# RMS-norm square sums at the end of each feed-forward block: engine split, scratch ring for the squares, and the column reduction

A Trainium2 kernel in Tile, reviewed for correctness before it was run.

## The reference

~~~python
import jax, jax.numpy as jnp
from jax import lax
import numpy as np
D_MODEL = 1024
BATCH = 1
SEQ = 1024
DEPTH = 2
DEC_BATCH = 8
DEC_SEQ = 4
PAST_LEN = 2048
PAGE_SIZE = 128
N_HEADS = 16
N_KV_HEADS = 4
HEAD_DIM = 64
GROUP = N_HEADS // N_KV_HEADS
WINDOW = 128
BLOCK = WINDOW
D_RNN = D_MODEL
N_LRU_BLOCKS = 4
LRU_BLOCK = D_RNN // N_LRU_BLOCKS
CONV_WIDTH = 4
LRU_C = 8.0
D_FF = -(-8 * D_MODEL // (3 * 256)) * 256
N_ATTN_LAYERS = (DEPTH + 1) // 2
N_REC_LAYERS = DEPTH // 2
EPS = 1e-6
NEG_INF = -1e30
kernel_name = "hybrid_swa_sink_rglru_decoder_step"
def rms_norm(x, g):
    xf = x.astype(jnp.float32)
    y = xf * lax.rsqrt(jnp.mean(xf * xf, axis=-1, keepdims=True) + EPS)
    return (y * g.astype(jnp.float32)).astype(x.dtype)
def alibi_slopes():
    return 2.0 ** (-8.0 * jnp.arange(1, N_HEADS + 1, dtype=jnp.float32) / N_HEADS)
def qkv_proj(h, w_qkv):
    B, T, _ = h.shape
    qkv = h @ w_qkv
    q = qkv[..., :N_HEADS * HEAD_DIM].reshape(B, T, N_KV_HEADS, GROUP, HEAD_DIM)
    k = qkv[..., N_HEADS * HEAD_DIM:(N_HEADS + N_KV_HEADS) * HEAD_DIM].reshape(B, T, N_KV_HEADS, HEAD_DIM)
    v = qkv[..., (N_HEADS + N_KV_HEADS) * HEAD_DIM:].reshape(B, T, N_KV_HEADS, HEAD_DIM)
    return q, k, v
def sink_attend(q, k, v, dist, valid, sinks):
    s = jnp.einsum('...qkgd,...skd->...kgqs', q, k, preferred_element_type=jnp.float32) * (HEAD_DIM ** -0.5)
    slopes = alibi_slopes().reshape(N_KV_HEADS, GROUP, 1, 1)
    s = jnp.where(valid, s - slopes * dist.astype(jnp.float32), NEG_INF)
    sink = jnp.broadcast_to(sinks.astype(jnp.float32).reshape(N_KV_HEADS, GROUP, 1, 1), s.shape[:-1] + (1,))
    p = jax.nn.softmax(jnp.concatenate([s, sink], axis=-1), axis=-1)[..., :-1]
    return jnp.einsum('...kgqs,...skd->...qkgd', p.astype(v.dtype), v)
def swa_prompt(h, w_qkv, w_o, sinks):
    B, S, _ = h.shape
    nb = S // BLOCK
    q, k, v = qkv_proj(h, w_qkv)
    qb = q.reshape(B, nb, BLOCK, N_KV_HEADS, GROUP, HEAD_DIM)
    kb = k.reshape(B, nb, BLOCK, N_KV_HEADS, HEAD_DIM)
    vb = v.reshape(B, nb, BLOCK, N_KV_HEADS, HEAD_DIM)
    zk = jnp.zeros_like(kb[:, :1])
    kk = jnp.concatenate([jnp.concatenate([zk, kb[:, :-1]], axis=1), kb], axis=2)
    vv = jnp.concatenate([jnp.concatenate([zk, vb[:, :-1]], axis=1), vb], axis=2)
    qi = jnp.arange(BLOCK)[:, None]
    si = jnp.arange(2 * BLOCK)[None, :]
    dist = qi - si + BLOCK
    band = (dist >= 0) & (dist <= WINDOW)
    key_pos = jnp.arange(nb)[:, None, None] * BLOCK - BLOCK + si
    valid = (band[None] & (key_pos >= 0))[:, None, None]
    o = sink_attend(qb, kk, vv, dist, valid, sinks)
    y = o.reshape(B, S, N_HEADS * HEAD_DIM) @ w_o
    return y, k[:, S - WINDOW:], v[:, S - WINDOW:]
def swa_sample(h, cache_k, cache_v, w_qkv, w_o, sinks):
    B, T, _ = h.shape
    q, k, v = qkv_proj(h, w_qkv)
    kk = jnp.concatenate([cache_k.astype(k.dtype), k], axis=1)
    vv = jnp.concatenate([cache_v.astype(v.dtype), v], axis=1)
    qi = jnp.arange(T)[:, None]
    si = jnp.arange(WINDOW + T)[None, :]
    dist = qi - si + WINDOW
    valid = (dist >= 0) & (dist <= WINDOW)
    o = sink_attend(q, kk, vv, dist, valid, sinks)
    y = o.reshape(B, T, N_HEADS * HEAD_DIM) @ w_o
    return y, kk[:, T:], vv[:, T:]
def lru_combine(left, right):
    a1, b1 = left
    a2, b2 = right
    return a1 * a2, a2 * b1 + b2
def recurrent_block(h, conv_state, h0, w_in, conv_w, conv_b, w_rg, b_rg, w_ig, b_ig, lam, w_out):
    B, T, _ = h.shape
    gate, xb = jnp.split(h @ w_in, 2, axis=-1)
    xp = jnp.concatenate([conv_state.astype(xb.dtype), xb], axis=1)
    xc = sum((xp[:, j:j + T] * conv_w[j] for j in range(CONV_WIDTH)), conv_b)
    xr = xc.reshape(B, T, N_LRU_BLOCKS, LRU_BLOCK)
    r = jax.nn.sigmoid(jnp.einsum('btnc,ncd->btnd', xr, w_rg) + b_rg.reshape(N_LRU_BLOCKS, LRU_BLOCK)).reshape(B, T, D_RNN)
    i = jax.nn.sigmoid(jnp.einsum('btnc,ncd->btnd', xr, w_ig) + b_ig.reshape(N_LRU_BLOCKS, LRU_BLOCK)).reshape(B, T, D_RNN)
    log_a = -LRU_C * r.astype(jnp.float32) * jax.nn.softplus(-lam.astype(jnp.float32))
    a = jnp.exp(log_a)
    b = jnp.sqrt(-jnp.expm1(2.0 * log_a)) * (i * xc).astype(jnp.float32)
    b = b.at[:, 0].add(a[:, 0] * h0.astype(jnp.float32))
    _, hs = lax.associative_scan(lru_combine, (a, b), axis=1)
    y = (hs.astype(h.dtype) * jax.nn.gelu(gate)) @ w_out
    return y, xp[:, T:], hs[:, -1]
def swiglu(h, w_in, w_out):
    g, u = jnp.split(h @ w_in, 2, axis=-1)
    return (jax.nn.silu(g) * u) @ w_out
def setup_inputs(seed: int = 0) -> dict:
    key = jax.random.key(seed)
    ks = jax.random.split(key, 24)
    f32 = jnp.float32
    nrm = lambda k, shape, s: jax.random.normal(k, shape, f32) * s
    qkv_w = (N_HEADS + 2 * N_KV_HEADS) * HEAD_DIM
    u = jax.random.uniform(ks[20], (N_REC_LAYERS, D_RNN), f32, minval=0.9, maxval=0.999)
    a_base = u ** (1.0 / LRU_C)
    return {
        "x_prompt": nrm(ks[0], (BATCH, SEQ, D_MODEL), 1.0),
        "x_sample": nrm(ks[1], (DEC_BATCH, DEC_SEQ, D_MODEL), 1.0),
        "cache_k": nrm(ks[2], (N_ATTN_LAYERS, DEC_BATCH, WINDOW, N_KV_HEADS, HEAD_DIM), 1.0),
        "cache_v": nrm(ks[3], (N_ATTN_LAYERS, DEC_BATCH, WINDOW, N_KV_HEADS, HEAD_DIM), 1.0),
        "state_conv": nrm(ks[4], (N_REC_LAYERS, DEC_BATCH, CONV_WIDTH - 1, D_RNN), 1.0),
        "state_h": nrm(ks[5], (N_REC_LAYERS, DEC_BATCH, D_RNN), 0.5),
        "attn_norm": 1.0 + nrm(ks[6], (N_ATTN_LAYERS, D_MODEL), 0.02),
        "w_qkv": nrm(ks[7], (N_ATTN_LAYERS, D_MODEL, qkv_w), D_MODEL ** -0.5),
        "w_attn_out": nrm(ks[8], (N_ATTN_LAYERS, N_HEADS * HEAD_DIM, D_MODEL), (N_HEADS * HEAD_DIM) ** -0.5),
        "attn_sinks": nrm(ks[9], (N_ATTN_LAYERS, N_HEADS), 1.0),
        "rec_norm": 1.0 + nrm(ks[10], (N_REC_LAYERS, D_MODEL), 0.02),
        "w_rec_in": nrm(ks[11], (N_REC_LAYERS, D_MODEL, 2 * D_RNN), D_MODEL ** -0.5),
        "conv_w": nrm(ks[12], (N_REC_LAYERS, CONV_WIDTH, D_RNN), CONV_WIDTH ** -0.5),
        "conv_b": nrm(ks[13], (N_REC_LAYERS, D_RNN), 0.1),
        "w_rgate": nrm(ks[14], (N_REC_LAYERS, N_LRU_BLOCKS, LRU_BLOCK, LRU_BLOCK), LRU_BLOCK ** -0.5),
        "b_rgate": nrm(ks[15], (N_REC_LAYERS, D_RNN), 0.1),
        "w_igate": nrm(ks[16], (N_REC_LAYERS, N_LRU_BLOCKS, LRU_BLOCK, LRU_BLOCK), LRU_BLOCK ** -0.5),
        "b_igate": nrm(ks[17], (N_REC_LAYERS, D_RNN), 0.1),
        "lru_lambda": jnp.log(a_base) - jnp.log1p(-a_base),
        "w_rec_out": nrm(ks[18], (N_REC_LAYERS, D_RNN, D_MODEL), D_RNN ** -0.5),
        "ffn_norm": 1.0 + nrm(ks[19], (DEPTH, D_MODEL), 0.02),
        "w_ffn_in": nrm(ks[21], (DEPTH, D_MODEL, 2 * D_FF), D_MODEL ** -0.5),
        "w_ffn_out": nrm(ks[22], (DEPTH, D_FF, D_MODEL), D_FF ** -0.5),
        "final_norm": 1.0 + nrm(ks[23], (D_MODEL,), 0.02),
    }
def reference(x_prompt, x_sample, cache_k, cache_v, state_conv, state_h, attn_norm, w_qkv, w_attn_out, attn_sinks, rec_norm, w_rec_in, conv_w, conv_b, w_rgate, b_rgate, w_igate, b_igate, lru_lambda, w_rec_out, ffn_norm, w_ffn_in, w_ffn_out, final_norm):
    xp, xs = x_prompt, x_sample
    nk_p, nv_p, nk_s, nv_s = [], [], [], []
    nc_p, nh_p, nc_s, nh_s = [], [], [], []
    for layer in range(DEPTH):
        j = layer // 2
        if layer % 2 == 0:
            yp, kp, vp = swa_prompt(rms_norm(xp, attn_norm[j]), w_qkv[j], w_attn_out[j], attn_sinks[j])
            ys, ks_, vs_ = swa_sample(rms_norm(xs, attn_norm[j]), cache_k[j], cache_v[j], w_qkv[j], w_attn_out[j], attn_sinks[j])
            nk_p.append(kp); nv_p.append(vp); nk_s.append(ks_); nv_s.append(vs_)
        else:
            rec_w = (w_rec_in[j], conv_w[j], conv_b[j], w_rgate[j], b_rgate[j], w_igate[j], b_igate[j], lru_lambda[j], w_rec_out[j])
            zc = jnp.zeros((xp.shape[0], CONV_WIDTH - 1, D_RNN), xp.dtype)
            zh = jnp.zeros((xp.shape[0], D_RNN), jnp.float32)
            yp, cp, hp = recurrent_block(rms_norm(xp, rec_norm[j]), zc, zh, *rec_w)
            ys, cs, hs = recurrent_block(rms_norm(xs, rec_norm[j]), state_conv[j], state_h[j], *rec_w)
            nc_p.append(cp); nh_p.append(hp); nc_s.append(cs); nh_s.append(hs)
        xp = xp + yp
        xs = xs + ys
        xp = xp + swiglu(rms_norm(xp, ffn_norm[layer]), w_ffn_in[layer], w_ffn_out[layer])
        xs = xs + swiglu(rms_norm(xs, ffn_norm[layer]), w_ffn_in[layer], w_ffn_out[layer])
    y_prompt = rms_norm(xp, final_norm)
    y_sample = rms_norm(xs, final_norm)
    return (y_prompt, y_sample, jnp.stack(nk_p), jnp.stack(nv_p), jnp.stack(nk_s), jnp.stack(nv_s), jnp.stack(nc_p), jnp.stack(nh_p), jnp.stack(nc_s), jnp.stack(nh_s))
_drawn_inputs = setup_inputs
def setup_inputs(seed=0):
    import zlib
    import numpy as np
    out = dict(_drawn_inputs(seed))
    spreads = {}
    factors = {'attn_norm': 2.724,
     'rec_norm': 7.824,
     'b_rgate': 2.717,
     'ffn_norm': 2.865,
     'final_norm': 24.272,
     'b_igate': 4.093}
    for name, (base, spread) in spreads.items():
        noise = np.random.default_rng([zlib.crc32(name.encode()), seed]).standard_normal(out[name].shape)
        drawn = base * np.exp(spread * noise) if base else spread * noise
        out[name] = __import__('jax').numpy.asarray(drawn.astype(out[name].dtype))
    for name, factor in factors.items():
        out[name] = (out[name] * factor).astype(out[name].dtype)
    return out
~~~

## The kernel before

This version passed the check below.

Parts that the change does not touch are left out, as marked.

~~~python
from contextlib import ExitStack
import concourse.bass as bass
import concourse.tile as tile
from concourse import mybir
F32 = mybir.dt.float32
F32R = mybir.dt.float32r
AF = mybir.ActivationFunctionType
OP = mybir.AluOpType
PSUM = bass.MemoryType.PSUM
P = 128
D = 1024
KB = D // P
FF = 2816
NF = FF // P
HD = 64
NH = 16
NKV = 4
SEQ = 1024
NB = SEQ // P
DB, DS = 8, 4
NS = DB * DS
EPS = 1e-6
BIG = -1e33
OFF = [0, 384, 768]
WID = [384, 384, 288]
NT = 3
NV = 6
VW = 192
NRAW = 2
NSLOT = 18
MAN = {mybir.EngineType.PE, mybir.EngineType.SP}
WMAX = 384
WARM = 20
NP0 = 1
PRI = 60
NSH = 4
POOLED = [(), (5, 7), (2, 5)]
VEC = {}
_o = 0
for _n, _w in (("attn_norm", 8), ("ffn0", 8), ("rec_norm", 8), ("ffn1", 8), ("final", 8),
               ("cw0", 8), ("cw1", 8), ("cw2", 8), ("cw3", 8), ("cb", 8), ("brg", 8), ("big", 8),
               ("lam", 8), ("sc", 192), ("sh", 64)):
    VEC[_n] = _o
    _o += _w
NVEC = _o
GAP = None
QSC, DIST, SSINK = 0, 8, 264
NCONST = 264
class Slots:
    def __init__(self, names):
        self.free = list(names)
    def get(self):
        return self.free.pop(0)
    def put(self, s):
        self.free.append(s)
class Weight:
    def __init__(self, src, ext=False):
        self.src, self.ext, self.t, self.slot, self.raw = src, ext, None, None, None
    def prep(self, k, early=False):
        nc = k.nc
        ok = [s for s in k.wslots.free if self.ext or s[0] is k.gw]
        if not ok:
            return False
        self.slot = ok[0]
        k.wslots.free.remove(self.slot)
        raw = self.raw = k.gw.tile([P, 1024], F32, name=k.nm("raw"), tag="raw", bufs=NRAW)
        nc.sync.dma_start(raw, self.src)
        self.t = self.slot[0].tile([P, 2, 1024], F32R, name=k.nm("w"), tag=self.slot[1])
# ... lines 69 to 71 left out
        else:
            nc.vector.tensor_tensor(self.t[:, 1, :], raw, self.t[:, 0, :].bitcast(F32), OP.subtract)
        return True
    def free(self, k):
        k.wslots.put(self.slot)
class Sums:
    def __init__(self, pair):
        self.pair, self.t, self.slots = pair, None, None
    def prep(self, k):
        nc = k.nc
        if len(k.wslots.free) < 2:
            return False
        self.slots = [k.wslots.get(), k.wslots.get()]
        tt = nc.vector.tensor_tensor
        g, u = (w.raw for w in self.pair)
        c, d = self.t = [s[0].tile([P, 2, 1024], F32R, name=k.nm("w"), tag=s[1]) for s in self.slots]
# ... lines 88 to 95 left out
        tt(d[:, 1, :], g, d[:, 0, :].bitcast(F32), OP.subtract)
        return True
    def free(self, k):
        for s in self.slots:
            k.wslots.put(s)
class Part:
    def __init__(self):
        self.t, self.slot = None, None
    def fill(self, k, raw):
        nc, pin = k.nc, k.tc.keep_in_program_order if k.pinned else lambda x: x
        self.slot = k.wslots.get()
        self.t = self.slot[0].tile([P, 2, 1024], F32R, name=k.nm("w"), tag=self.slot[1])
        pin(nc.scalar.activation(self.t[:, 0, :], raw, AF.Copy))
        pin(nc.vector.tensor_tensor(self.t[:, 1, :], raw, self.t[:, 0, :].bitcast(F32), OP.subtract))
    def free(self, k):
        k.wslots.put(self.slot)
class Mixed:
    def __init__(self, src):
        self.src, self.w, self.s = src, Part(), Part()
    def load(self, k):
        self.raw = k.gw.tile([P, 1024], F32, name=k.nm("raw"), tag="raw", bufs=NRAW)
        k.nc.sync.dma_start(self.raw, self.src)
    def parts(self, k):
        self.w.fill(k, self.raw)
        a, b, c, d = (self.raw[:, i * 256:(i + 1) * 256] for i in range(4))
        tt = k.nc.gpsimd.tensor_tensor
        tt(d, c, d, OP.add)
        tt(c, a, c, OP.subtract)
# ... lines 124 to 135 left out
class Gate:
    def __init__(self):
        self.t, self.open = None, False
    def prep(self, k):
        return self.open
class Operand:
    def __init__(self, src, W, slots):
        self.src, self.W, self.slots, self.t, self.slot = src, W, slots, None, None
    def prep(self, k):
        ok = [x for x in self.slots if x[1].free]
        if not ok:
            return False
        self.pool, self.home = ok[0]
        self.slot = self.home.get()
        t = self.pool().tile([P, 2, 2, WMAX], F32, name=k.nm("o"), tag=self.slot)
# ... lines 151 to 161 left out
def merge(main, *sides):
    out, pos = [], [0] * len(sides)
    n = max(len(main), 1)
    for i, it in enumerate(main):
        out.append(it)
        for k, s in enumerate(sides):
            to = len(s) * (i + 1) // n
            while pos[k] < to:
                pos[k] += 1
                if s[pos[k] - 1] is GAP and i < n - 1:
                    break
                if s[pos[k] - 1] is not GAP:
                    out.append(s[pos[k] - 1])
    return out
def weave(main, rounds):
# ... lines 177 to 180 left out
    for i, (before, after) in enumerate(rounds):
        to = total * (i + 1) // n
        out += before
        while pos < len(main) and (done < to or i == n - 1 or not isinstance(main[pos], Item)):
            done += isinstance(main[pos], Item)
            out.append(main[pos])
# ... lines 187 to 189 left out
class Kern:
    def __init__(self, tc, I, O):
        self.tc, self.nc, self.I, self.O = tc, tc.nc, I, O
        self.uid = 0
    def nm(self, s):
        self.uid += 1
        return f"{s}_{self.uid}"
    def act_tile(self, shape, dt, name):
        s = self.slots.get()
        return self.gp.tile(shape, dt, name=self.nm(name), tag=s), s
    def freeall(self, xs):
        for x in xs:
            self.slots.put(x[1])
    def bank(self, kind="mm"):
        return self.psp.tile([P, 512], F32, name=self.nm(kind), tag=kind, bufs=self.psb[kind])
    def tmp(self, shape, tag, dt=F32, bufs=2):
        return self.tp.tile(shape, dt, name=self.nm(tag), tag=tag, bufs=bufs)
    def prep_next(self, early=True):
        assert self.todo.pop(0).prep(self, early)
    def early_lows(self):
        for i in range(2):
            w, raw = self.early[i]
            for h in range(2):
                c = slice(h * 512, h * 512 + 512)
                self.nc.gpsimd.tensor_tensor(w[:, 1, c], raw[:, c], w[:, 0, c].bitcast(F32), OP.subtract)
    def drive(self, items):
        need = [w for it in items if isinstance(it, Item) for w in it.order]
        todo = self.todo = []
        for w in need:
            if w not in todo:
                todo.append(w)
        for it in items:
            if it is GAP:
                continue
            if not isinstance(it, Item):
                it()
            else:
                while any(w.t is None for w in it.needs):
                    assert todo.pop(0).prep(self)
                post = it.fn(*[w.t for w in it.needs])
                for w in it.frees:
                    w.free(self)
                while todo and todo[0].prep(self):
                    todo.pop(0)
                for f in it.mid:
                    f()
                if post:
                    post()
    def mm3(self, out, wh, wl, xh, xl, first, last, more=False):
        mm = lambda *a, **k: self.nc.tensor.matmul(*a, skip_group_check=more, **k)
        mm(out, wh, xh, start=first, stop=False)
        mm(out, wh, xl, start=False, stop=False)
        mm(out, wl, xh, start=False, stop=last)
    def proj(self, w, xs, W):
        ps = self.bank()
        for kb in range(KB):
            self.proj_part(ps, w, xs, W, kb)
        return ps
    def proj_item(self, w, xs, W, fin):
        box = []
        def part(t, h):
            if h == 0:
                box.append(self.bank())
            for kb in range(4 * h, 4 * h + 4):
                self.proj_part(box[0], t, xs(), W, kb)
            if h:
                return fin(box.pop())
        it = Item(lambda t: part(t, 0) or part(t, 1), [w])
        it.halves = [Item(lambda t: part(t, 0), [w], []), Item(lambda t: part(t, 1), [w])]
        return it
    def proj_part(self, ps, w, xs, W, kb):
        x = xs[kb // 2][0]
        c = kb % 2
        self.mm3(ps[:, :W], w[:, 0, kb * P:(kb + 1) * P], w[:, 1, kb * P:(kb + 1) * P],
                 x[:, c, 0, :W], x[:, c, 1, :W], kb == 0, kb == KB - 1)
    def xview(self, t, kb):
        return self.xt[t][kb // 4][0][:, kb % 4, :WID[t]]
    def split(self, hi, lo, src, scale=None):
        nc = self.nc
        if scale is None:
            nc.scalar.activation(hi, src, AF.Copy)
            nc.vector.tensor_tensor(lo, src, hi.bitcast(F32), OP.subtract)
        else:
            nc.scalar.activation(hi, src, AF.Copy, scale=scale)
            nc.vector.scalar_tensor_tensor(lo, src, scale, hi.bitcast(F32), op0=OP.mult, op1=OP.subtract)
    def square(self, t, kb):
        nc = self.nc
        W = WID[t]
        if t not in self.acc:
            self.acc[t] = self.gt.tile([P, WMAX], F32, name=self.nm("acc"), tag="acc", bufs=2)
            if W < WMAX:
                nc.gpsimd.memset(self.acc[t][:, W:WMAX], 0.0)
            nc.scalar.activation(self.acc[t][:, :W], self.xview(t, kb), AF.Square)
        else:
            sq = self.gt.tile([P, WMAX], F32, name=self.nm("sq"), tag="xs", bufs=2)
            nc.scalar.activation(sq[:, :W], self.xview(t, kb), AF.Square)
            nc.vector.tensor_tensor(self.acc[t][:, :W], self.acc[t][:, :W], sq[:, :W], OP.add)
    def rms(self, t):
        nc = self.nc
        mm = nc.tensor.matmul
        ps = self.bank()
        for b in range(3):
            mm(ps[:, WMAX + b:WMAX + b + 1], self.acc[t][:, b * P:(b + 1) * P], self.ones[:, 0:1], start=True, stop=True)
        del self.acc[t]
        col = self.gt.tile([P, 2, 3], F32, name=self.nm("rc"), tag="rc", bufs=2)
        with self.tc.high_priority(PRI):
            nc.vector.tensor_scalar(col[:, 0, :], ps[:, WMAX:WMAX + 3], 1.0 / D, EPS, op0=OP.mult, op1=OP.add)
            nc.gpsimd.tensor_tensor(col[:, 1, :], col[:, 0, :], self.mhalf, OP.pow)
        self.col[t] = col
    def spread(self, t, direct):
        nc = self.nc
        W = WID[t]
        mm = nc.tensor.matmul
        ps = self.bank()
        for b in range(3):
            o, n = b * P, min(P, W - b * P)
            mm(ps[:, o:o + n], self.col[t][:, 1, b:b + 1].to_broadcast([P, P]), self.ident[:, :n], start=True, stop=True)
        self.rp[t] = ps
        if direct:
            self.rs[t] = ps
            return
        rs = self.gt.tile([P, WMAX], F32, name=self.nm("rs"), tag="rs", bufs=2)
# ... lines 312 to 315 left out
    def norm_steps(self, t, gname, drop=False, direct=False):
        nc = self.nc
        W = WID[t]
# ... lines 319 to 324 left out
        def apply(kb):
            if kb == 0:
                self.xn[t] = []
            if kb % 2 == 0:
                self.xn[t].append(self.act_tile([P, 2, 2, WMAX], F32R, "xn"))
            o = self.xn[t][-1][0]
            x = self.xview(t, kb)
            y = x if aside else self.gt.tile([P, WMAX], F32, name=self.nm("xs"), tag="xs", bufs=2)[:, :W]
            nc.vector.scalar_tensor_tensor(y, x, self.gcol(gname, kb), self.rs[t][:, :W], op0=OP.mult, op1=OP.mult)
            self.split(o[:, kb % 2, 0, :W], o[:, kb % 2, 1, :W], y)
            if (drop or aside and t == 2) and kb % 4 == 3:
                self.freeall([self.xt[t][kb // 4]])
        return [GAP, start, GAP, lambda: self.spread(t, direct)] + [lambda kb=kb: apply(kb) for kb in range(KB)]
    def lead_norm(self, kb):
        if kb == 0:
            self.xn[0] = []
        if kb % 2 == 0:
            self.xn[0].append(self.act_tile([P, 2, 2, WMAX], F32R, "xn"))
        o = self.xn[0][-1][0]
        self.split(o[:, kb % 2, 0, :], o[:, kb % 2, 1, :], self.xview(0, kb), self.gcol("attn_norm", kb))
    def lead_square(self, kb):
        self.square(0, kb)
        if kb % 4 == 3:
            self.freeall([self.xt[0][kb // 4]])
    def load_x(self, t):
        self.xt[t] = [self.act_tile([P, 4, WMAX], F32, "x") for _ in range(2)]
        for kb in range(0, KB, 2):
            self.x_piece(t, kb, 2)
    def x_piece(self, t, kb, n):
        self.nc.sync.dma_start(self.xt[t][kb // 4][0][:, kb % 4:kb % 4 + n, :WID[t]], self.I[f"x{t}"][:, kb:kb + n, :])
    def first_norm(self, t):
        return [lambda: self.load_x(t)] + [lambda kb=kb: self.square(t, kb) for kb in range(KB)] + \
            self.norm_steps(t, "attn_norm", drop=True)
    def qkv_items(self, t):
        nc = self.nc
        W = WID[t]
        PW = 384 if t < 2 else 256
        nblk = PW // P
        def scaled(ps, g=1.0):
            y = self.gt.tile([P, WMAX], F32, name=self.nm("xs"), tag="xs", bufs=2)
# ... lines 365 to 382 left out
        def v_item(w0, w1, b):
            wv = (w0, w1)
            n = P if b < nblk else NS
            ps = self.bank("mm" if t else "s")
            for kb in range(KB):
                x = self.xn[t][kb // 2][0]
# ... lines 389 to 392 left out
                xl = x[:, c, 1, b * P:b * P + n]
                mm = nc.tensor.matmul
                mm(ps[:n, :256], xh, wvh, start=kb == 0, stop=False)
                mm(ps[:n, :256], xh, wvl, start=False, stop=False)
                mm(ps[:n, :256], xl, wvh, start=False, stop=kb == KB - 1)
            if t == 0 and b == 0:
                self.rms(t)
            if t == 0 and b == 1:
                self.spread(t, False)
                for f in self.kposts:
                    f()
            def post():
                if b < nblk:
                    i = OFF[t] // P + b
                    src = ps
                    if t == 0:
                        src = self.gt.tile([P, WMAX], F32, name=self.nm("xs"), tag="xs", bufs=2)
# ... lines 410 to 447 left out
    def att_rounds(self, t):
# ... lines 449 to 452 left out
        def scores(u):
# ... lines 454 to 458 left out
            N = nk * P
# ... lines 460 to 477 left out
        def soft_(u):
            jobs, nk, i, p, hp = st[u]
            N = nk * P
# ... lines 481 to 498 left out
        def scale_(u):
            s, sm, nk, i = st[u]
            N = nk * P
# ... lines 502 to 553 left out
    def sample_rounds(self, rounds, first):
        nc, tc = self.nc, self.tc
        mm = nc.tensor.matmul
        SK = 2 * P + 8
# ... lines 558 to 627 left out
    def out_fin(self, ps, t, m, src, last=KB - 1):
        W = WID[t]
# ... lines 630 to 637 left out
    def attn_phase(self):
        nc, tc = self.nc, self.tc
        st = ExitStack()
        def enter():
            pool = lambda n, **k: st.enter_context(tc.tile_pool(name=n, bufs=1, **k))
# ... lines 643 to 646 left out
            self.kT = [kv.tile([P, 2, SEQ], F32R, name=f"kT{p}") for p in range(2)]
            self.V = kv.tile([P, NV, 2, 2 * VW], F32R, name="V")
            nc.gpsimd.memset(self.V.rearrange("p n k (a b) -> p (n k a) b", a=2)[:, :, 64:128].bitcast(F32), 0.0)
            self.k32 = kv.tile([P, 2, P + NS], F32, name="k32")
            self.v32 = kv.tile([P, 256], F32, name="v32")
            self.vs32 = kv.tile([NS, 256], F32, name="vs32")
            self.sbias = kv.tile([P, 2 * P + 8], F32, name="sbias")
            self.qs = kv.tile([P, 2, 4, 4, 8], F32, name="qs")
            self.as32 = kv.tile([P, 2, 4, 4, 8], F32, name="as32")
            self.cst = kv.tile([P, NCONST], F32, name="cst")
            self.sink = kv.tile([P, NH], F32, name="sink")
            self.ssink = kv.tile([P, 1], F32, name="ssink")
# ... lines 659 to 684 left out
        L = [enter, lead, warm, self.prep_next] + piece[:NP0] + [self.prep_next] + piece[NP0:]
        L += [lambda kb=kb: self.lead_norm(kb) for kb in range(KB)] + [self.early_lows]
        L += [lambda: self.prep_next(False), head] + [lambda kb=kb: self.lead_square(kb) for kb in range(KB)]
        L += merge(self.qkv_items(0), [consts] + f1)
        L += weave(merge(self.qkv_items(1), self.first_norm(2)), self.att_rounds(0))
# ... lines 690 to 695 left out
    def ffn_phase(self, l, before, after):
        nc, tc = self.nc, self.tc
        I = self.I
        st = ExitStack()
        hs = Slots([f"h{i}" for i in range(6)])
        T, HD_, OD = {}, {}, {}
        n0, n1 = after
        pools = [(lambda: self.hp, hs), (lambda: self.gp, self.slots)]
        NCH = (NF - 2) // 4
        KEEP = ("b11", "b21", "b22", "t1", "t2", "t3", "t4")
        NPL = 2
        tt = nc.vector.tensor_tensor
        def enter():
            pool = lambda n, **k: st.enter_context(tc.tile_pool(name=f"{n}{l}", bufs=1, **k))
# ... lines 710 to 713 left out
            for t in range(NT):
                HD_[t] = dp.tile([P, 2, 2, WID[t]], F32, name=self.nm("hd"), tag=f"hd{t}")
            for c in range(NCH):
                for i in KEEP:
                    OD[c, i] = dp.tile([P, 2, 2, WMAX], F32, name=self.nm("od"), tag=f"od{c}{i}")
                for i in range(2):
                    OD[c, i] = dp.tile([P, 2, 2, WID[2]], F32, name=self.nm("od"), tag=f"od{c}{i}")
            if l == 0:
                self.psp = self.late.enter_context(tc.tile_pool(name="ps", bufs=1, space=PSUM))
                self.psb = {"mm": 8}
            for i in range(3):
                self.wslots.put((wp, f"x{i}"))
# ... lines 726 to 732 left out
        def keep(dst, src):
            W = src.shape[-1]
            T["n"] = T.get("n", 0) + 1
            hi = self.tmp([P, WMAX], "hi", bufs=1) if T["n"] % 2 else \
                self.gt.tile([P, WMAX], F32, name=self.nm("hi"), tag="xs", bufs=2)
# ... lines 738 to 742 left out
        def keep_pair(f, h0, h1):
            c, j, half = place(f)
            g = lambda tag: self.gt.tile([P, WMAX], F32, name=self.nm("t"), tag=tag, bufs=2)
            od = lambda i: OD[c, i][:, j]
            if half == 0:
                st1 = T["even"] = (g("acc"), h1)
                tt(st1[0], h1, h0, OP.subtract)
                keep(od("b11"), h0)
                return
            t1, b12 = T.pop("even")
            t2, t4 = g("rs"), g("acc")
            tt(t2, h1, t1, OP.subtract)
            tt(b12, h1, b12, OP.subtract)
# ... lines 756 to 758 left out
        def h_in(wg, wu, f, t, mid=(), last=False):
            W = WID[t]
# ... lines 761 to 764 left out
            if last:
                self.freeall(self.xn[t])
            def post():
                sg = self.tmp([P, WMAX], "sg")
# ... lines 769 to 773 left out
        def put(i, j, y):
            if j == 0:
                T[i] = []
            if j % 2 == 0:
                if i == 4:
                    T[i].append((self.act_tile([P, 2, 2, WMAX], F32R, "T"), self.slots))
                else:
                    s = hs.get()
                    T[i].append(((self.hp.tile([P, 2, 2, WMAX], F32R, name=self.nm("T"), tag=s), s), hs))
            o = T[i][-1][0][0]
            self.split(o[:, j % 2, 0, :], o[:, j % 2, 1, :], y)
        def sums(j):
            y11, y12, y21, y22 = (self.xview(t, kb) for t, kb in ((0, j), (1, j), (0, j + 4), (1, j + 4)))
            tt(y11, y12, y11, OP.subtract)
            put(1, j, y11)
            tt(y12, y22, y12, OP.subtract)
            put(3, j, y12)
            tt(y22, y22, y11, OP.subtract)
            put(2, j, y22)
            tt(y21, y21, y22, OP.subtract)
            put(4, j, y21)
            if j == 3:
                self.freeall(self.xt[0] + self.xt[1])
        def reload(i):
            for t in range(NT):
                if i == 0:
                    self.xt[t] = []
                self.xt[t].append(self.act_tile([P, 4, WMAX], F32, "x"))
                nc.sync.dma_start(self.xt[t][i][0][:, :, :WID[t]], self.xd[t][:, 4 * i:4 * i + 4, :])
        def seven(wg, wu, ws, f):
            wc, wd = ws
            B11, B21, B22 = self.xn[0][:2], self.xn[0][2:], self.xn[1][2:]
            Tx = {i: [x[0] for x in T[i]] for i in (1, 2, 3, 4)}
            def prod(ps, w, half, xs, first):
                for j in range(4):
                    x = xs[j // 2][0][:, j % 2]
                    c = slice(half * 512 + j * P, half * 512 + (j + 1) * P)
                    self.mm3(ps[:, :WMAX], w[:, 0, c], w[:, 1, c], x[:, 0, :], x[:, 1, :], first and j == 0, j == 3, not first)
            A, B, Dk = self.bank(), self.bank(), self.bank()
            p7, u2 = small(f"e{2 * (f % 2)}"), small(f"e{2 * (f % 2) + 1}")
            sg = self.tmp([P, WMAX], "sg")
            prod(A, wg, 0, B11, True)
            nc.scalar.activation(sg, A[:, :WMAX], AF.Copy)
            prod(Dk, wc, 0, Tx[3], True)
            nc.scalar.activation(p7, Dk[:, :WMAX], AF.Copy)
            prod(A, wd, 0, Tx[2], False)
            nc.scalar.activation(u2, A[:, :WMAX], AF.Copy)
            prod(B, wg, 1, B21, True)
            tt(sg, B[:, :WMAX], sg, OP.add)
            nc.scalar.activation(sg, sg, AF.Silu)
            prod(A, wc, 1, Tx[1], False)
            tt(p7, A[:, :WMAX], p7, OP.add)
            prod(Dk, wu, 1, Tx[4], False)
            tt(u2, Dk[:, :WMAX], u2, OP.add)
            prod(A, wd, 1, B22, False)
            if f == NF - 1:
                self.freeall(self.xn[0] + self.xn[1][2:])
                for i in (1, 2, 3, 4):
                    for x, s in T[i]:
                        s.put(x[1])
            def post():
                g1 = self.gt.tile([P, WMAX], F32, name=self.nm("xs"), tag="xs", bufs=2)
# ... lines 836 to 840 left out
        def add(t, m, ps):
            x = self.xview(t, m)
            tc.keep_in_program_order(tt(x, ps[:, :WID[t]], x, OP.add))
        def h_out(w0, w1, h, t, steps):
            W = WID[t]
            ws = (w0, w1)
            for m in range(KB):
                ps = self.bank()
                for c in range(2):
                    self.mm3(ps[:, :W], ws[c][:, 0, m * P:(m + 1) * P], ws[c][:, 1, m * P:(m + 1) * P],
                             h[:, c, 0, :W], h[:, c, 1, :W], c == 0, c == 1)
                x = self.xview(t, m)
                with tc.high_priority(PRI):
                    tt(x, ps[:, :W], x, OP.add)
                if l == 1 or t < 2:
                    with tc.high_priority(PRI if t == 2 else 0):
                        self.square(t, m)
                for fn in steps.get(m, ()):
                    fn()
        def plain(w, hh, m):
            W = WID[2]
            ps = self.bank()
            for j in range(2):
                for half in range(2):
                    c = slice((m % 2 * 2 + half) * 256 + j * P, (m % 2 * 2 + half) * 256 + (j + 1) * P)
                    self.mm3(ps[:, :W], w[:, 0, c], w[:, 1, c], hh[j][:, half, 0, :W], hh[j][:, half, 1, :W],
                             j + half == 0, j + half == 2)
            add(2, m, ps)
        def unit(w, ws, o, mp, steps):
            b11, t3, b21, t2, h0, h1, t4, t1, b22 = o
            m0, m1 = 2 * mp, 2 * mp + 1
            def prod(ps, w, q, x, first):
                for j in range(2):
                    c = slice(q * 256 + j * P, q * 256 + (j + 1) * P)
                    self.mm3(ps[:, :WMAX], w[:, 0, c], w[:, 1, c], x[:, j, 0, :], x[:, j, 1, :],
                             first and j == 0, j == 1, not first)
            A, B, Dk = self.bank(), self.bank(), self.bank()
            prod(A, w, 0, b11, True)
            add(0, m0, A)
            prod(Dk, ws, 2, t3, True)
            add(1, m1, Dk)
            prod(B, w, 1, b21, True)
            add(0, m0, B)
            steps[0]()
            prod(A, ws, 0, t2, False)
            add(0, m1, A)
            steps[1]()
            plain(w, (h0, h1), m0)
            prod(Dk, w, 3, t4, False)
            add(0, m1, Dk)
            prod(A, ws, 3, t1, False)
            add(1, m1, A)
            plain(w, (h0, h1), m1)
            prod(A, ws, 1, b22, False)
            add(1, m0, A)
        def pair(f):
            return [Weight(I[f"wg{l}"][f], True), Weight(I[f"wu{l}"][f], True)]
        def ins(f, mid=((), (), ())):
            w = pair(f)
# ... lines 900 to 905 left out
        def second():
            O = [[Operand(lambda c=c, i=i: OD[c, i], WMAX if isinstance(i, str) else WID[2], pools)
                  for i in ("b11", "t3", "b21", "t2", 0, 1, "t4", "t1", "b22")] for c in range(NCH)]
            M = [Mixed(I[f"wz{l}"][c, mp]) for c in range(NCH) for mp in range(4)]
            n = len(M)
            M += [Whole(I[f"wd{l}"][k]) for k in range(2)]
            H = [Operand(lambda t=t: HD_[t], WID[t], pools) for t in range(NT)]
            gate = Gate()
            def do(u, what):
                if u < len(M):
                    getattr(M[u], what)(self)
            def fetch(c, i, j):
                for o in O[c][i:j]:
                    assert o.prep(self)
            def pin(on):
                self.pinned = on
            lead = [[lambda: reload(0), lambda: fetch(0, 0, 3)], [lambda: do(0, "load")],
                    [lambda: do(0, "parts"), lambda: do(0, "sums"), lambda: do(1, "load")],
                    [lambda: fetch(0, 3, 9), lambda: reload(1)], [lambda: do(1, "parts"), lambda: do(2, "load")],
                    [lambda: pin(True)], [lambda: pin(False)]]
            items = []
            for u in range(n):
                c, mp = divmod(u, 4)
                def s0(u=u, c=c, mp=mp):
                    if mp < 3 and c + 1 < NCH:
                        fetch(c + 1, 3 * mp, 3 * mp + 3)
                    if mp < 3 and c + 1 == NCH:
                        assert H[mp].prep(self)
                    do(u + 1, "sums")
                    do(u + 3, "load")
                    gate.open = u == n - 1
                st = (s0, lambda u=u: do(u + 2, "parts"))
                p = [M[u].w, M[u].s]
                items.append(Item(lambda a, b, *y, mp=mp, st=st: unit(a, b, y, mp, st), p + O[c],
                                  p + (O[c] if mp == 3 else []), [gate]))
            w = [x.w for x in M[n:]]
            steps = [{}, {2: n0[1:2], 5: n0[3:4]}, {1: n1[1:2], 4: n1[3:4]}]
            last = [Item(lambda a, b, h, t=t: h_out(a, b, h, t, steps[t]), w + [H[t]],
                         (w if t == 2 else []) + [H[t]], [gate]) for t in range(NT)]
            return lead, items, last
        L = [enter]
        a = ins(0, (before[1], (), ()))
        b = ins(1, (before[3], (), ()))
        s = [lambda j=j: sums(j) for j in range(4)]
        L += before[0] + [a[0]] + before[2] + [b[0]] + before[4] + s[:2] + [a[1]] + s[2:] + [b[1]]
        L += [lambda: self.freeall(self.xn[1][:2]), a[2], b[2]]
        lead, units, p = second()
        for f in range(NPL, NF - 2):
            L += blocks(f)
        y, z = blocks(NF - 2), blocks(NF - 1)
        z[0].mid = lead[3]
        L += lead[0] + [y[0]] + lead[1] + [y[1]] + lead[2] + [z[0]] + lead[4] + [z[1]] + lead[5]
        for i, x in enumerate(units):
            if l == 0 and i < DB:
                L.append(lambda b=i: self.caches(b))
            L.append(x)
        L += lead[6] + p[:2] + n0[4:] + [p[2]] + n1[4:]
        if l == 0:
            L += [lambda m=m: self.square(2, m) for m in range(KB)]
        return L, leave
    def rec_phase(self):
        nc, tc = self.nc, self.tc
        st = ExitStack()
        V_ = self.vec
        col = self.gcol
        Y, S = {0: [], 1: [], 2: []}, {}
        def enter():
            pool = lambda n, **k: st.enter_context(tc.tile_pool(name=n, bufs=1, **k))
            self.yp = pool("yR")
            self.tp = pool("tR")
            self.carry = self.yp.tile([P, KB, 3], F32, name="carry")
            self.hlast = self.yp.tile([P, KB], F32, name="hlast")
            self.ocv = self.yp.tile([P, KB, 9, 3], F32, name="ocv")
            self.ohs = self.yp.tile([P, KB, 9], F32, name="ohs")
# ... lines 980 to 987 left out
        def xb_item(w, t, m):
            W, PW = width(t)
# ... lines 990 to 995 left out
            def post():
# ... lines 997 to 1004 left out
                if t == 2:
# ... lines 1006 to 1008 left out
                    nc.vector.tensor_copy(sb[:, :, 3:7], bt(xb[:, 3 + PW:3 + W]))
                    xs = bt(x[:, PW:W])
                    for j in range(3):
                        nc.vector.scalar_tensor_tensor(xs, sb[:, :, j:j + 4], col(f"cw{j}", m), xs,
                                                       op0=OP.mult, op1=OP.add)
                    nc.vector.tensor_copy(self.ocv[:, m, 0, :], self.carry[:, m, :])
# ... lines 1015 to 1017 left out
        def gb_item(w, t, m):
            W, PW = width(t)
            ps = self.proj(w, self.xn[t], W)
            if m == KB - 1:
                self.freeall(self.xn[t])
            def post():
                g = self.tmp([P, WMAX], f"gl{par(t, m // 2)}{m % 2}", bufs=1)
# ... lines 1025 to 1027 left out
        def gates(wg, t, n):
            W, PW = width(t)
# ... lines 1030 to 1047 left out
        def decay(t, n):
            W, PW = width(t)
# ... lines 1050 to 1056 left out
            for c in range(2):
                r, i, a = u[0, c], u[1, c], u["a", c]
                a2 = self.tmp([P, WMAX], "a2", bufs=1)
                nc.scalar.activation(a2[:, :W], a[:, :W], AF.Square)
                nc.vector.scalar_tensor_tensor(r[:, :W], a2[:, :W], 1.0, r[:, :W], op0=OP.add, op1=OP.mult)
                nc.vector.tensor_tensor(i[:, :W], i[:, :W], u["x"][:, c, :W], OP.mult)
# ... lines 1063 to 1067 left out
        def scan(t, n):
            W, PW = width(t)
            u = S.pop((t, n))
            if t == 1:
                Y[t].append((self.yp.tile([P, 2, 2, WMAX], F32R, name=self.nm("y"), tag=f"y{n}"), None))
            else:
                Y[t].append(self.act_tile([P, 2, 2, WMAX], F32R, "y"))
            y = Y[t][n][0]
            for c in range(2):
# ... lines 1077 to 1098 left out
        def out(ts, m):
            return shared("wro", m, ts, lambda w, t, m: self.out_item(w, t, m, Y, (NSH - 1) % KB if t == 2 else KB - 1))
        def zipped(main, steps):
            steps = steps + [[]] * (len(main) - len(steps))
            return [x for i, it in enumerate(main) for x in [it] + steps[i]]
        norm2 = self.norm_steps(2, "rec_norm")
        L, pend = [enter], []
# ... lines 1106 to 1138 left out
    def softplus_cols(self, cp):
        nc = self.nc
        lam = self.vec[:, VEC["lam"]:VEC["lam"] + 8]
        T = [cp.tile([P, 8], F32, name=f"sp{i}") for i in range(4)]
# ... lines 1143 to 1157 left out
        self.cc = cp.tile([P, 8], F32, name="cc")
        self.nc_ = cp.tile([P, 8], F32, name="ncc")
        ts_(self.cc, T[3], -8.0, None, op0=OP.mult)
        ts_(self.nc_, T[3], 8.0, None, op0=OP.mult)
    def final_steps(self, t):
        nc = self.nc
        W = WID[t]
        def apply(kb):
            x = self.xview(t, kb)
            if kb in POOLED[t]:
                nc.gpsimd.tensor_tensor(x, x, self.rs[t][:, :W], OP.mult)
            else:
                nc.vector.scalar_tensor_tensor(x, x, self.gcol("final", kb), self.rp[t][:, :W], op0=OP.mult, op1=OP.mult)
# ... lines 1171 to 1174 left out
        def head():
            self.rms(t)
            for kb in POOLED[t]:
                x = self.xview(t, kb)
                nc.scalar.activation(x, x, AF.Copy, scale=self.gcol("final", kb))
        return [GAP, head, GAP, lambda: self.spread(t, False)] + [lambda kb=kb: apply(kb) for kb in range(KB)]
    def run(self):
        nc, tc = self.nc, self.tc
        with tc.tile_pool(name="const", bufs=1) as cp, tc.tile_pool(name="g", bufs=1) as self.gp, \
                tc.tile_pool(name="gw", bufs=1) as self.gw, tc.tile_pool(name="gt", bufs=1) as self.gt, \
                tc.manual_schedule(engines=MAN), ExitStack() as self.late:
            dp = self.late.enter_context(tc.tile_pool(name="xd", bufs=1, space=bass.MemoryType.DRAM))
            self.xd = [dp.tile([P, KB, WID[t]], F32, name=f"xd{t}") for t in range(NT)]
            self.slots = Slots([f"a{i}" for i in range(NSLOT)])
            self.wslots = Slots([(self.gw, f"w{i}") for i in range(3)])
            self.early = []
            self.pinned = False
            self.xt, self.xn, self.acc, self.rs, self.q, self.att, self.hl, self.rp, self.col = {}, {}, {}, {}, {}, {}, {}, {}, {}
            self.ones = cp.tile([P, P], F32, name="ones")
            self.vec = cp.tile([P, NVEC], F32, name="vec")
            self.mhalf = cp.tile([P, 3], F32, name="mhalf")
            nc.vector.memset(self.mhalf, -0.5)
            nc.vector.memset(self.ones, 1.0)
            self.ident = cp.tile([P, P], F32, name="ident")
            n2, n1, n3 = self.norm_steps(2, "ffn0"), self.norm_steps(1, "ffn1"), self.norm_steps(2, "ffn1")
            A, endA = self.attn_phase()
            F0, endF0 = self.ffn_phase(0, [[], n2[1:2], n2[3:], [], []],
                                       [self.norm_steps(0, "rec_norm"), self.norm_steps(1, "rec_norm")])
            R, endR = self.rec_phase()
            F1, endF1 = self.ffn_phase(1, [n1[1:2], n1[3:], [], n3[1:2], n3[3:]],
                                       [self.final_steps(0), self.final_steps(1)])
            self.drive(A + [endA] + F0 + [endF0, lambda: self.softplus_cols(cp)] + R + [endR] + F1 +
# ... lines 1207 to 1210 left out
def kernel(**inputs):
# ... lines 1212 to 1214 left out
    A = {k: np.asarray(v) for k, v in inputs.items()}
# ... lines 1216 to 1280 left out
    outs.update(nkpT=(2, P, P), nksT=(2, P, NS), nvp=(P, 256), nkc=(DB, P - DS, 256), nvs=(DB, P, 256),
                oconv=(P, KB, 9, 3), oh=(P, KB, 9))
    nc = bacc.Bacc("TRN2", target_bir_lowering=False, num_devices=1, dynamic_dma_scratch_size=1024)
    I = {k: nc.dram_tensor(f"in_{k}", v.shape, mybir.dt.from_np(v.dtype), kind="ExternalInput").ap() for k, v in arr.items()}
    O = {k: nc.dram_tensor(f"out_{k}", s, F32, kind="ExternalOutput").ap() for k, s in outs.items()}
# ... lines 1286 to 1288 left out
    R = {k: np.asarray(r[f"out_{k}"]) for k in outs}
# ... lines 1290 to 1298 left out
~~~

## The change

The change takes load off the Vector engine while the feed-forward output is added back and the next norm's squares are summed. A table, `SQUARES`, picks for each token tile and feature block whether the running sum is updated on Vector or GpSimd. The squares go into a four-deep ring in a spare activation slot instead of the two `xs` buffers. For the last block of the last tile, the square skips the running sum and goes straight to the ones-matmul, which adds it to the reduction in PSUM. The points at which the second tile's norm steps are issued move accordingly, and so does one of the pooled final-norm blocks.

~~~diff
--- before.py
+++ after.py
@@ -33,9 +33,10 @@
 WARM = 20
 NP0 = 1
 PRI = 60
 NSH = 4
-POOLED = [(), (5, 7), (2, 5)]
+POOLED = [(), (3, 7), (2, 5)]
+SQUARES = [["vggggggg", "vvvvvvvv"], ["vggggggg", "vvvvgggv", "vggggvvp"]]
 VEC = {}
 _o = 0
 for _n, _w in (("attn_norm", 8), ("ffn0", 8), ("rec_norm", 8), ("ffn1", 8), ("final", 8),
                ("cw0", 8), ("cw1", 8), ("cw2", 8), ("cw3", 8), ("cb", 8), ("brg", 8), ("big", 8),
@@ -271,26 +272,43 @@
             nc.vector.tensor_tensor(lo, src, hi.bitcast(F32), OP.subtract)
         else:
             nc.scalar.activation(hi, src, AF.Copy, scale=scale)
             nc.vector.scalar_tensor_tensor(lo, src, scale, hi.bitcast(F32), op0=OP.mult, op1=OP.subtract)
-    def square(self, t, kb):
+    def square(self, t, kb, to="v"):
         nc = self.nc
         W = WID[t]
         if t not in self.acc:
             self.acc[t] = self.gt.tile([P, WMAX], F32, name=self.nm("acc"), tag="acc", bufs=2)
             if W < WMAX:
                 nc.gpsimd.memset(self.acc[t][:, W:WMAX], 0.0)
             nc.scalar.activation(self.acc[t][:, :W], self.xview(t, kb), AF.Square)
         else:
-            sq = self.gt.tile([P, WMAX], F32, name=self.nm("sq"), tag="xs", bufs=2)
+            if self.ring:
+                sq = self.ring[0]
+                self.ring = self.ring[1:] + [sq]
+            else:
+                sq = self.gt.tile([P, WMAX], F32, name=self.nm("sq"), tag="xs", bufs=2)
+            if to == "p":
+                if W < WMAX:
+                    nc.gpsimd.memset(sq[:, W:WMAX], 0.0)
+                nc.scalar.activation(sq[:, :W], self.xview(t, kb), AF.Square)
+                self.more[t] = sq
+                return
             nc.scalar.activation(sq[:, :W], self.xview(t, kb), AF.Square)
-            nc.vector.tensor_tensor(self.acc[t][:, :W], self.acc[t][:, :W], sq[:, :W], OP.add)
+            e = nc.gpsimd if to == "g" else nc.vector
+            e.tensor_tensor(self.acc[t][:, :W], self.acc[t][:, :W], sq[:, :W], OP.add)
     def rms(self, t):
         nc = self.nc
         mm = nc.tensor.matmul
         ps = self.bank()
         for b in range(3):
-            mm(ps[:, WMAX + b:WMAX + b + 1], self.acc[t][:, b * P:(b + 1) * P], self.ones[:, 0:1], start=True, stop=True)
+            mm(ps[:, WMAX + b:WMAX + b + 1], self.acc[t][:, b * P:(b + 1) * P], self.ones[:, 0:1], start=True,
+               stop=t not in self.more, skip_group_check=t in self.more)
+        if t in self.more:
+            sq = self.more.pop(t)
+            for b in range(3):
+                mm(ps[:, WMAX + b:WMAX + b + 1], sq[:, b * P:(b + 1) * P], self.ones[:, 0:1], start=False, stop=True,
+                   skip_group_check=True)
         del self.acc[t]
         col = self.gt.tile([P, 2, 3], F32, name=self.nm("rc"), tag="rc", bufs=2)
         with self.tc.high_priority(PRI):
             nc.vector.tensor_scalar(col[:, 0, :], ps[:, WMAX:WMAX + 3], 1.0 / D, EPS, op0=OP.mult, op1=OP.add)
@@ -793,8 +811,14 @@
             tt(y21, y21, y22, OP.subtract)
             put(4, j, y21)
             if j == 3:
                 self.freeall(self.xt[0] + self.xt[1])
+        def ring():
+            T["ring"] = [self.act_tile([P, 4, WMAX], F32, "sq")]
+            self.ring = [T["ring"][0][0][:, k] for k in range(4)]
+        def unring():
+            self.ring = []
+            self.freeall(T["ring"])
         def reload(i):
             for t in range(NT):
                 if i == 0:
                     self.xt[t] = []
@@ -853,9 +877,9 @@
                 with tc.high_priority(PRI):
                     tt(x, ps[:, :W], x, OP.add)
                 if l == 1 or t < 2:
                     with tc.high_priority(PRI if t == 2 else 0):
-                        self.square(t, m)
+                        self.square(t, m, SQUARES[l][t][m])
                 for fn in steps.get(m, ()):
                     fn()
         def plain(w, hh, m):
             W = WID[2]
@@ -921,9 +945,9 @@
                 self.pinned = on
             lead = [[lambda: reload(0), lambda: fetch(0, 0, 3)], [lambda: do(0, "load")],
                     [lambda: do(0, "parts"), lambda: do(0, "sums"), lambda: do(1, "load")],
                     [lambda: fetch(0, 3, 9), lambda: reload(1)], [lambda: do(1, "parts"), lambda: do(2, "load")],
-                    [lambda: pin(True)], [lambda: pin(False)]]
+                    [lambda: pin(True)], [lambda: pin(False), ring]]
             items = []
             for u in range(n):
                 c, mp = divmod(u, 4)
                 def s0(u=u, c=c, mp=mp):
@@ -938,9 +962,9 @@
                 p = [M[u].w, M[u].s]
                 items.append(Item(lambda a, b, *y, mp=mp, st=st: unit(a, b, y, mp, st), p + O[c],
                                   p + (O[c] if mp == 3 else []), [gate]))
             w = [x.w for x in M[n:]]
-            steps = [{}, {2: n0[1:2], 5: n0[3:4]}, {1: n1[1:2], 4: n1[3:4]}]
+            steps = [{}, {2: n0[1:2], 5: n0[3:4]}, {2: n1[1:2], 5: n1[3:4]} if l else {3: n1[1:2], 6: n1[3:4]}]
             last = [Item(lambda a, b, h, t=t: h_out(a, b, h, t, steps[t]), w + [H[t]],
                          (w if t == 2 else []) + [H[t]], [gate]) for t in range(NT)]
             return lead, items, last
         L = [enter]
@@ -960,8 +984,9 @@
                 L.append(lambda b=i: self.caches(b))
             L.append(x)
         L += lead[6] + p[:2] + n0[4:] + [p[2]] + n1[4:]
         if l == 0:
+            L += [unring]
             L += [lambda m=m: self.square(2, m) for m in range(KB)]
         return L, leave
     def rec_phase(self):
         nc, tc = self.nc, self.tc
@@ -1188,8 +1213,9 @@
             self.slots = Slots([f"a{i}" for i in range(NSLOT)])
             self.wslots = Slots([(self.gw, f"w{i}") for i in range(3)])
             self.early = []
             self.pinned = False
+            self.ring, self.more = [], {}
             self.xt, self.xn, self.acc, self.rs, self.q, self.att, self.hl, self.rp, self.col = {}, {}, {}, {}, {}, {}, {}, {}, {}
             self.ones = cp.tile([P, P], F32, name="ones")
             self.vec = cp.tile([P, NVEC], F32, name="vec")
             self.mhalf = cp.tile([P, 3], F32, name="mhalf")
~~~

## The check

The check is the build for the chip, then a run in the instruction-level simulator with its race detector on. The run must end, and the outputs must be finite and agree with the reference within bounds. The ways it can end:

A. it passes
B. a data race: two accesses to the same memory (SBUF, PSUM or DRAM) that nothing orders, a PSUM bank conflict among them
C. a semaphore race: a wait that different increments can meet, or an increment or clear that is not ordered with a wait and can change what the wait sees
D. deadlock or hang: instructions wait on each other for ever, whether the build finds the cycle, the simulator stops, or the run times out
E. NaN or inf turns up in an output or on the way
F. wrong values: finite, but they differ from the reference by more than the check allows
G. a read of memory that was never written or still holds another tile's data, or an access out of bounds
H. the build refuses the kernel: no space, an operand or instruction that the hardware rules do not allow, or a check of the builder such as low-precision accumulation
I. the chip stops the program with an error

## The review, before the run

**Reduction in `rms`, the riskiest place.** The `p` code occurs once, at `SQUARES[1][2][7]`, so only the final norm of tile 2 takes the new branch. There `self.more[2]` holds the square of block 7, and `acc[2]` holds blocks 0 to 6.

The first loop issues three matmuls into one bank, at columns 384, 385 and 386, each with `start=True` and, because `t in self.more`, `stop=False`. The second loop then issues three with `start=False` to the same columns.

The Trainium skill's page on PSUM says that a start matmul clears the written-bits of the whole 2 KiB bank over the quadrants it writes. It keeps the data. A later matmul without start overwrites wherever the bit is clear. All six outputs cover 128 partitions, hence all four quadrants.

| Matmul | Bits set afterwards | Effect |
|---|---|---|
| b=0 start | 384 | writes acc sum |
| b=1 start | 385 only | 384 keeps data, loses bit |
| b=2 start | 386 only | 385 loses bit too |
| b=0 no start | 384, 386 | **overwrites** 384 with block 7 only |
| b=1 no start | 384, 385, 386 | **overwrites** 385 with block 7 only |
| b=2 no start | 384, 385, 386 | adds, as intended |

Columns 384 and 385 serve tokens 0 to 255 of tile 2, which are prompt rows 768 to 1023. Their mean square keeps about one eighth of its value, so `pow(-0.5)` comes out about sqrt(8) = 2.8 times too large. Those rows of `y_prompt` are scaled up by that factor. The 32 sample tokens sit in b=2 and stay right.

The values are finite. `skip_group_check=t in self.more` switches off the group check that would be expected to object to overlapping groups. The old code was safe because each column was complete after one matmul. Another accumulation in this style, `prod(A, wd, 0, Tx[2], False)` in `seven`, has one region per bank and no other start in between.

**Ring buffer.** The four views are slices of one tile. ACT writes a view, GpSimd or Vector reads it, and Tile orders the reuse four squares later. In layer 1 the `p` square is the 21st ring use, and no later square takes its view before `rms(2)` reads it.

**Uninitialised columns.** For tile 2, W is 288. The `p` branch zeroes `sq[:, W:WMAX]`, and the first block zeroes the same columns of `acc`. The b=2 stationary slice 256:384 is fully written.

**Slots.** At `ring` the units' operands are freed. Six `x` slots, at most three H operands and one ring slot are held. In layer 0 the norms add 4 + 4, so the total is at most 18 even if every H stayed in this pool. `unring` runs before the remaining `square(2, m)` calls, which fall back to `xs`. Layer 1 never returns its slot, but nothing needs it afterwards.

**Size.** `[P, 4, WMAX]` F32 has the same bytes as the `x` tiles with these tags.

**`acc` with two buffers.** `rms(0)` runs at m=2 of tile 1, before tile 2 allocates its `acc`. The later position of `rms(1)` leaves two live buffers, so no cycle arises.

**Engines.** The GpSimd adds touch SBUF only, so PSUM access rules are met. Adds on mixed engines all go through `acc`, which orders them.

**Indices.** `SQUARES[0]` has two strings, and the guard `l == 1 or t < 2` keeps t=2 away from it. Every string has eight letters.

**`POOLED` and `steps`.** Block 3 in place of 5 is scaled in `head` and multiplied in `apply` from the same table. In both layers rms still precedes spread.

The place that deserves the least trust is the pair of loops in `rms`, where three open groups share a bank.

Chances: A 11%, B 2%, C 1%, D 2%, E 1%, F 78%, G 2%, H 3%, I 0%.

Forecast: F

## The result

The version gave wrong values.

~~~text
output 0 (1, 1024, 1024): relative error 9.149e-01 (under 2e-2 is asked for); farthest at (0, 995, 918): -337.4703674316406 for -118.16712188720703
output 1 (8, 4, 1024): relative error 3.576e-06 (under 2e-2 is asked for); farthest at (4, 3, 30): 9.592275619506836 for 9.592774391174316
output 2 (1, 1, 128, 4, 64): relative error 5.989e-07 (under 2e-2 is asked for); farthest at (0, 0, 60, 0, 53): -7.5776472091674805 for -7.577632427215576
output 3 (1, 1, 128, 4, 64): relative error 6.035e-07 (under 2e-2 is asked for); farthest at (0, 0, 90, 0, 59): -8.526494026184082 for -8.526508331298828
output 4 (1, 8, 128, 4, 64): relative error 1.929e-07 (under 2e-2 is asked for); farthest at (0, 5, 125, 2, 17): -7.968545436859131 for -7.968552589416504
output 5 (1, 8, 128, 4, 64): relative error 1.968e-07 (under 2e-2 is asked for); farthest at (0, 4, 126, 0, 20): 7.041292190551758 for 7.041282653808594
output 6 (1, 1, 3, 1024): relative error 3.480e-06 (under 2e-2 is asked for); farthest at (0, 0, 0, 853): -9.534409523010254 for -9.534307479858398
output 7 (1, 1, 1024): relative error 5.556e-06 (under 2e-2 is asked for); farthest at (0, 0, 659): 15.98470687866211 for 15.984517097473145
output 8 (1, 8, 3, 1024): relative error 1.965e-06 (under 2e-2 is asked for); farthest at (0, 4, 2, 416): 1.180055022239685 for 1.1799612045288086
output 9 (1, 8, 1024): relative error 3.363e-06 (under 2e-2 is asked for); farthest at (0, 3, 121): 13.390481948852539 for 13.39058780670166
~~~

## The repair

A later version passed the same check. Against the failing version:

~~~diff
--- before.py
+++ after.py
@@ -29,19 +29,19 @@
 NRAW = 2
 NSLOT = 18
 MAN = {mybir.EngineType.PE, mybir.EngineType.SP}
 WMAX = 384
 WARM = 20
 NP0 = 1
 PRI = 60
 NSH = 4
 POOLED = [(), (3, 7), (2, 5)]
-SQUARES = [["vggggggg", "vvvvvvvv"], ["vggggggg", "vvvvgggv", "vggggvvp"]]
+SQUARES = [["vggggggg", "vvvvvvvv"], ["vggggggg", "vvvvgggv", "vggggvvv"]]
 VEC = {}
 _o = 0
 for _n, _w in (("attn_norm", 8), ("ffn0", 8), ("rec_norm", 8), ("ffn1", 8), ("final", 8),
                ("cw0", 8), ("cw1", 8), ("cw2", 8), ("cw3", 8), ("cb", 8), ("brg", 8), ("big", 8),
                ("lam", 8), ("sc", 192), ("sh", 64)):
     VEC[_n] = _o
     _o += _w
 NVEC = _o
 GAP = None
@@ -281,39 +281,27 @@
             if W < WMAX:
                 nc.gpsimd.memset(self.acc[t][:, W:WMAX], 0.0)
             nc.scalar.activation(self.acc[t][:, :W], self.xview(t, kb), AF.Square)
         else:
             if self.ring:
                 sq = self.ring[0]
                 self.ring = self.ring[1:] + [sq]
             else:
                 sq = self.gt.tile([P, WMAX], F32, name=self.nm("sq"), tag="xs", bufs=2)
-            if to == "p":
-                if W < WMAX:
-                    nc.gpsimd.memset(sq[:, W:WMAX], 0.0)
-                nc.scalar.activation(sq[:, :W], self.xview(t, kb), AF.Square)
-                self.more[t] = sq
-                return
             nc.scalar.activation(sq[:, :W], self.xview(t, kb), AF.Square)
             e = nc.gpsimd if to == "g" else nc.vector
             e.tensor_tensor(self.acc[t][:, :W], self.acc[t][:, :W], sq[:, :W], OP.add)
     def rms(self, t):
         nc = self.nc
         mm = nc.tensor.matmul
         ps = self.bank()
         for b in range(3):
-            mm(ps[:, WMAX + b:WMAX + b + 1], self.acc[t][:, b * P:(b + 1) * P], self.ones[:, 0:1], start=True,
-               stop=t not in self.more, skip_group_check=t in self.more)
-        if t in self.more:
-            sq = self.more.pop(t)
-            for b in range(3):
-                mm(ps[:, WMAX + b:WMAX + b + 1], sq[:, b * P:(b + 1) * P], self.ones[:, 0:1], start=False, stop=True,
-                   skip_group_check=True)
+            mm(ps[:, WMAX + b:WMAX + b + 1], self.acc[t][:, b * P:(b + 1) * P], self.ones[:, 0:1], start=True, stop=True)
         del self.acc[t]
         col = self.gt.tile([P, 2, 3], F32, name=self.nm("rc"), tag="rc", bufs=2)
         with self.tc.high_priority(PRI):
             nc.vector.tensor_scalar(col[:, 0, :], ps[:, WMAX:WMAX + 3], 1.0 / D, EPS, op0=OP.mult, op1=OP.add)
             nc.gpsimd.tensor_tensor(col[:, 1, :], col[:, 0, :], self.mhalf, OP.pow)
         self.col[t] = col
     def spread(self, t, direct):
         nc = self.nc
         W = WID[t]
@@ -1208,19 +1196,19 @@
         with tc.tile_pool(name="const", bufs=1) as cp, tc.tile_pool(name="g", bufs=1) as self.gp, \
                 tc.tile_pool(name="gw", bufs=1) as self.gw, tc.tile_pool(name="gt", bufs=1) as self.gt, \
                 tc.manual_schedule(engines=MAN), ExitStack() as self.late:
             dp = self.late.enter_context(tc.tile_pool(name="xd", bufs=1, space=bass.MemoryType.DRAM))
             self.xd = [dp.tile([P, KB, WID[t]], F32, name=f"xd{t}") for t in range(NT)]
             self.slots = Slots([f"a{i}" for i in range(NSLOT)])
             self.wslots = Slots([(self.gw, f"w{i}") for i in range(3)])
             self.early = []
             self.pinned = False
-            self.ring, self.more = [], {}
+            self.ring = []
             self.xt, self.xn, self.acc, self.rs, self.q, self.att, self.hl, self.rp, self.col = {}, {}, {}, {}, {}, {}, {}, {}, {}
             self.ones = cp.tile([P, P], F32, name="ones")
             self.vec = cp.tile([P, NVEC], F32, name="vec")
             self.mhalf = cp.tile([P, 3], F32, name="mhalf")
             nc.vector.memset(self.mhalf, -0.5)
             nc.vector.memset(self.ones, 1.0)
             self.ident = cp.tile([P, P], F32, name="ident")
             n2, n1, n3 = self.norm_steps(2, "ffn0"), self.norm_steps(1, "ffn1"), self.norm_steps(2, "ffn1")
             A, endA = self.attn_phase()
~~~

## Which parts matter

Each of these was run through the same check:

- only the part of the repair at lines 38 to 38 (from `SQUARES = [["vggggggg", "vvvvvvvv"], ["vggggggg", "vvvvgggv", "vggggvv`) of the failing version: passed the check
- only the part of the repair at lines 290 to 295 (from `if to == "p":`) of the failing version: passed the check
- only the part of the repair at lines 304 to 310 (from `mm(ps[:, WMAX + b:WMAX + b + 1], self.acc[t][:, b * P:(b + 1) * P], se`) of the failing version: gave wrong values, as before

## Why

**The fault.** In `SQUARES` the last letter of `"vggggvvp"` gives code `p` to layer 1, tile 2, block 7. `square` then stores that block's square with `self.more[t] = sq` and leaves it out of `acc[2]`. `rms(2)` is meant to add it in PSUM.

There the first loop issues three matmuls with `start=True` and `stop=t not in self.more` (False) to columns 384, 385 and 386 of one bank. The second loop issues three with `start=False` to the same columns.

The Trainium skill's page on PSUM states that a start matmul clears the written-bits, not the data, of the whole 2 KiB bank in every quadrant it writes, and that a non-start matmul overwrites where the bit is clear. Each output here covers 128 partitions, so all four quadrants. In order:

1. The start for b=1 clears the bit of column 384, and the start for b=2 clears 384 again and 385. Only 386 keeps its bit.
2. The non-start matmuls for b=0 and b=1 find clear bits and replace the sum of blocks 0 to 6 with block 7 alone.
3. The non-start matmul for b=2 adds, as meant.

**Against the message.** Columns 384 and 385 serve tokens 0 to 255 of tile 2, which are prompt rows 768 to 1023. One block of eight is left, so the inverse root is about sqrt(8) = 2.83 times too large. The farthest element is in row 995, which is token 227 of the tile and so in b=1. Its ratio is -337.47 / -118.17 = 2.86, a block share of about 0.123.

If the relative error is a ratio of norms, a quarter of the rows, each off by about 1.83 times its true value, gives about 0.5 × 1.83 = 0.915. The tool reports 0.9149. Output 1, the sample tokens in b=2, is right to 3.6e-6, as step 3 requires. Outputs 2 to 9 do not use the final norm.

**The repair.** Changing `p` to `v` passes alone, because then nothing fills `self.more`. Each column again gets a single complete matmul.

Removing the `if to == "p":` branch also passes alone. `p` then falls to `nc.gpsimd if to == "g" else nc.vector`, so Vector adds block 7 into `acc`.

Rewriting only the loops in `rms` still gives wrong values. The branch still sets block 7 aside and nothing adds it, so the sum lacks about an eighth. By arithmetic that is a factor near sqrt(8/7) = 1.07 on all of tile 2, sample tokens included; the figures of that run are not printed.

Either of the first two parts is therefore enough. They cure the fault by giving up the PSUM addition. The `rms` edit and the removal of `self.more` from `run` are then clean-up. The ring, the engine split, `POOLED` and the moved `steps` all stay in the passing version, so they played no part.

**An alternative that keeps the idea.** Issue each column's non-start matmul directly after its start, inside one loop over b. Later starts then clear only bits of finished columns. Not run.

**Not settled.** `skip_group_check` is true on all six of these matmuls. Whether the check would have refused the order without it was not run.

## On a chip

Yes: the PSUM page reports, as measured on trn2, that a second group's start in the same bank and quadrants makes the first group's next non-start matmul overwrite its partial sum, with no error raised. A chip should therefore give the same inflated rows silently; no chip run of this kernel is shown.

## The review in hindsight

The review was right, and the deciding step was its table of the six matmuls in issue order, with the set of live bits after each. It did not stop at the fact that each column is started once and then accumulated. It asked what the starts for b=1 and b=2 do to column 384.

It then carried the bit state through to the output: prompt rows 768 to 1023 scaled by about 2.8, sample tokens right. The run shows row 995 off by 2.86 and output 1 within 3.6e-6.

Its contrasts also helped. The old loop was safe because each column was complete after one matmul, and `prod(A, wd, 0, Tx[2], False)` has one region per bank. The ring, slot and `acc` items it closed as safe are in the version that passed.

## What to carry to other kernels

When a change splits one PSUM reduction into a start matmul and a later accumulating one, list every matmul into that bank in issue order and carry the written-bits along. A start for a neighbouring column clears the bits of columns that still wait for their second term. Finish each column's group before the next start in the same bank and quadrants. Treat a newly added `skip_group_check` as a place to do this by hand, since the result can be finite, and then only a comparison of values shows the error.
